# A change to a kernel

A Trainium2 kernel in raw Bass. Each change is traced through the code before it is run; then its result is given, and at the end why.

## The inputs

From the reference program:

~~~python
D_MODEL = 1024
BATCH = 1
SEQ = 512
DEPTH = 1
DEC_BATCH = 8
DEC_SEQ = 4
PAST_LEN = 4096
PAGE_SIZE = 128
RWKV_HEADS = 8
RWKV_HEAD_DIM = 64
RWKV_WIDTH = RWKV_HEADS * RWKV_HEAD_DIM
LORA_W = 64
LORA_A = 64
LORA_V = 32
LORA_G = 128
RWKV_SPLITS = (RWKV_WIDTH, 2 * RWKV_WIDTH, 3 * RWKV_WIDTH, 3 * RWKV_WIDTH + LORA_W, 3 * RWKV_WIDTH + LORA_W + LORA_A)
RWKV_COLS = 3 * RWKV_WIDTH + LORA_W + LORA_A + LORA_G
GN_EPS = RWKV_HEAD_DIM * 1e-5
CONV_WIDTH = 31
CONV_CH = 512
CONV_BUF = CONV_WIDTH - 1
N_MEM = 256
MEM_HEADS = 4
MEM_HEAD_DIM = 128
MEM_WIDTH = MEM_HEADS * MEM_HEAD_DIM
N_BRANCH = 3
OFF_GLU = RWKV_COLS
OFF_Q = OFF_GLU + 2 * CONV_CH
OFF_GATE = OFF_Q + MEM_WIDTH
IN_COLS = OFF_GATE + N_BRANCH * D_MODEL
N_EXPERTS = 128
TOP_K = 8
D_EXPERT = 256
D_SHARED = 256
ROUTED_SCALE = 2.5
MOE_BLOCK = 64
LN_EPS = 1e-5
ALPHA = (2 * DEPTH) ** 0.25
BETA = (8 * DEPTH) ** -0.25
kernel_name = 'rwkv7_conformer_memattn_moe_deepnorm_step'
~~~

The reference program's inputs, by name, type and shape:

~~~text
x_prompt: float32 [1, 512, 1024]
x_sample: float32 [8, 4, 1024]
state_wkv: float32 [1, 8, 8, 64, 64]
state_shift: float32 [1, 8, 1024]
state_conv: float32 [1, 8, 30, 512]
cache_mem_k: float32 [1, 8, 256, 4, 128]
cache_mem_v: float32 [1, 8, 256, 4, 128]
mem_prompt: float32 [1, 256, 1024]
w_in: float32 [1, 1024, 6400]
w_in_vmix: float32 [0, 1024, 32]
mu_shift: float32 [1, 1792]
mu_vmix: float32 [0, 32]
w0: float32 [1, 512]
w_up: float32 [1, 64, 512]
a0: float32 [1, 512]
a_up: float32 [1, 64, 512]
v0: float32 [0, 512]
v_up: float32 [0, 32, 512]
g_up: float32 [1, 128, 512]
k_k: float32 [1, 512]
k_a: float32 [1, 512]
r_k: float32 [1, 8, 64]
lnx_g: float32 [1, 512]
lnx_b: float32 [1, 512]
w_o_a: float32 [1, 512, 1024]
conv_w: float32 [1, 31, 512]
conv_b: float32 [1, 512]
cn_g: float32 [1, 512]
cn_b: float32 [1, 512]
w_o_b: float32 [1, 512, 1024]
w_mem_kv: float32 [1, 1024, 1024]
w_o_c: float32 [1, 512, 1024]
w_out: float32 [1, 1024, 1024]
ln1_g: float32 [1, 1024]
ln1_b: float32 [1, 1024]
ln2_g: float32 [1, 1024]
ln2_b: float32 [1, 1024]
w_router: float32 [1, 1024, 128]
b_router: float32 [1, 128]
w_e1: float32 [1, 128, 1024, 256]
w_e3: float32 [1, 128, 1024, 256]
w_e2: float32 [1, 128, 256, 1024]
w_s1: float32 [1, 1024, 256]
w_s3: float32 [1, 1024, 256]
w_s2: float32 [1, 256, 1024]
~~~

## The kernel

This version passes the check below. Parts that the changes do not touch are left out, as marked.

~~~python
from contextlib import ExitStack
import concourse.bass as bass
from concourse import mybir
F32 = mybir.dt.float32
U32 = mybir.dt.uint32
I32 = mybir.dt.int32
ALU = mybir.AluOpType
ACT = mybir.ActivationFunctionType
AX = mybir.AxisListType
ds = bass.ds
P = 128
D = 1024
KD = D // P
SEQ, BS, TS = 512, 8, 4
SB = TS + 1
NS = BS * SB
NT = SEQ + NS
HALF = NT // 2
W = 512
# ... lines 20 to 32 left out
NE, TOPK, DE = 128, 8, 256
# ... lines 34 to 38 left out
SLOTS = 64
FAR = 8192.0
TILES = [(i * P, P) for i in range(SEQ // P)] + [(SEQ, NS)]
NTT = len(TILES)
# ... lines 43 to 49 left out
ARENA = 50688
WEXP = 6 * 1024
# ... lines 52 to 63 left out
O_TOP = ARENA - 2 * WEXP
# ... lines 65 to 73 left out
        self.ident = self.sb("ident", [P, P])
# ... lines 75 to 81 left out
        self.slot = self.sb("slot", [P, 2 * SLOTS])
        self.half = self.sb("half", [P, 1])
# ... lines 84 to 89 left out
        self.index = self.sb("index", [P, 4, 2], U32)
        self.ps = [ctx.enter_context(nc.psum_tensor(f"bank{i}", [P, 512], F32)) for i in range(8)]
    def sb(self, name, shape, dt=F32):
        return self.ctx.enter_context(self.nc.sbuf_tensor(name, shape, dt))
    def sem(self, name):
        if name not in self.sems:
            self.sems[name] = self.nc.alloc_semaphore(name=name)
        return self.sems[name]
# ... lines 98 to 105 left out
    def at(self, offset, *shape):
        n = 1
        for s in shape:
            n *= s
        assert offset + n <= ARENA
        v = self.arena[:, offset:offset + n]
        if len(shape) == 2:
            return v.rearrange("p (a b) -> p a b", a=shape[0])
        if len(shape) == 3:
            return v.rearrange("p (a b c) -> p a b c", a=shape[0], b=shape[1])
        if len(shape) == 4:
            return v.rearrange("p (a b c d) -> p a b c d", a=shape[0], b=shape[1], c=shape[2])
        return v
def sample_cols(ap):
    return ap.rearrange("p (b s) -> p b s", s=SB)[:, :, 1:SB]
def stage_load(nc, m, io):
# ... lines 122 to 132 left out
    s_t, s_e = m.sem("turned"), m.sem("turned_copied")
# ... lines 134 to 145 left out
    with nc.Block() as block:
# ... lines 147 to 212 left out
        def _(pe):
            pe.wait_ge(s_const, 1)
            for g, (sem, val, n, sources, _) in enumerate(groups):
# ... lines 216 to 221 left out
                last.then_inc(s_t, 1)
        @block.vector
        def _(dve):
            for g, (_, _, n, sources, out) in enumerate(groups):
                dve.wait_ge(s_t, g + 1)
                src = m.ps[g % 8][:, 0:n * len(sources)]
                if len(out.shape) == 3:
                    src = src.rearrange("p (k n) -> p k n", n=n)
                if len(out.shape) == 4:
                    src = src.rearrange("p (k b i) -> p k b i", k=KW, b=BS // 2)
# ... lines 232 to 235 left out
                dve.tensor_copy(out, src).then_inc(s_e, 1)
            dve.wait_ge(s_e, len(groups))
            dve.memset(proj[:, :, 0:1], 0.0)
def stage_project(nc, m, io):
# ... lines 240 to 254 left out
    with nc.Block() as block:
        @block.sync
        def _(sp):
            def load(n, col):
                sp.dma_start(wbuf[:, n % 2], w_in[:, :, ds(col, P)]).then_inc(s_w[n % 2], 16)
            load(0, OFF_GLU)
            load(1, OFF_GLU + P)
            for t0, tn, col in ((2, N_GLU - 2, OFF_GLU + 2 * P), (T_RW, N_RW, 0), (T_Q, N_Q, OFF_Q)):
                with sp.Fori(0, tn // 2) as i:
                    for u in range(2):
                        sp.wait_ge(s_mm, 2 * i + t0 + u - 1)
                        sp.dma_start(wbuf[:, u], w_in[:, :, ds((2 * i + u) * P + col, P)]).then_inc(s_w[u], 16)
# ... lines 267 to 319 left out
        def _(act):
            act.sem_inc(s_free, 2)
            def copy_tiles(first, count, func):
                with act.Fori(0, count // 2) as i:
                    for u in range(2):
                        act.wait_ge(s_mm, 2 * i + first + u + 1)
# ... lines 326 to 328 left out
                        act.wait_ge(s_ev, 2 * i + first + u + 1)
                        act.sem_inc(s_free, 1)
# ... lines 331 to 335 left out
            act.activation(last_rows[0:BS * TS, 1, :], m.ps[5][0:BS * TS, :], ACT.Copy).then_inc(s_gc, 1)
            for g in range(4):
                act.wait_ge(m.sem("mem_turned"), g + 1)
                act.activation(memT[:, 4 * (g % 2):4 * (g % 2) + 4, (g // 2) * P:(g // 2 + 1) * P],
                               m.ps[g][:, :].rearrange("p (k n) -> p k n", k=4), ACT.Copy).then_inc(m.sem("memT_ready"), 1)
            for half in range(2):
                act.wait_ge(m.sem("mem_weights_used"), 2 * half + 2)
# ... lines 343 to 392 left out
def stage_prepare(nc, m, io):
# ... lines 394 to 397 left out
    up, down, before = m.at(O_UP, KW, SEQ), m.at(O_DOWN, KW, SEQ), m.at(O_BEFORE, KW, NT)
# ... lines 399 to 402 left out
    rows = m.at(O_TOP + KW * NT + KW * NS, 6, W)
    sem = m.sem
    s_w, s_in = sem("lora_weights"), sem("lora_inputs")
    s_mm, s_ev = sem("prepare_product"), sem("prepare_copied")
    halves = [(h * HALF, (h + 1) * HALF) for h in range(2)]
    with nc.Block() as block:
        @block.sync
        def _(sp):
# ... lines 411 to 414 left out
            for q in range(6):
                sp.dma_start(io["sample_vectors"][:, :, q, :].rearrange("h r i -> r h i"),
                             rows[0:NS, q, :].rearrange("r (h i) -> r h i", i=HD)).then_inc(sem("sample_vectors_out"), 16)
            sp.wait_ge(sem("sample_vectors_out"), 96)
        @block.tensor
        def _(pe):
# ... lines 421 to 426 left out
            pe.wait_ge(s_in, 1)
# ... lines 428 to 448 left out
        def _(act):
            act.activation(proj[0:64, T_WA, 1:PW], proj[0:64, T_WA, 1:PW], ACT.Tanh)
            act.activation(proj[:, T_G, 1:PW], proj[:, T_G, 1:PW], ACT.Sigmoid).then_inc(s_in, 1)
            g = 0
            for j in range(KW):
                for out, func, vec in ((rate, ACT.Sigmoid, V_W0), (agate, ACT.Sigmoid, V_A0), (outg, ACT.Copy, None)):
                    act.wait_ge(s_mm, g + 1)
                    for h, (a, b) in enumerate(halves):
                        src = m.ps[2 * (g % 4) + h][:, 0:HALF]
# ... lines 458 to 468 left out
            act.activation(decay_s, rate[:, :, SEQ:NT], ACT.Exp, scale=-1.0).then_inc(sem("sample_decay"), 1)
# ... lines 470 to 472 left out
            for q in range(6):
                act.wait_ge(sem("sample_rows"), q + 1)
                act.activation(rows[0:NS, q, :], m.ps[q][0:NS, :], ACT.Copy).then_inc(sem("sample_rows_copied"), 1)
        @block.vector
        def _(dve):
# ... lines 478 to 497 left out
            dve.sem_inc(sem("key_sums"), 1)
# ... lines 499 to 523 left out
def stage_wkv(nc, m, io):
# ... lines 525 to 528 left out
    up, down, before = m.at(O_UP, KW, SEQ), m.at(O_DOWN, KW, SEQ), m.at(O_BEFORE, KW, NT)
# ... lines 530 to 549 left out
    sem = m.sem
# ... lines 551 to 554 left out
    s_y, s_yd, s_yt, s_yc = sem("y_done"), sem("y_spread"), sem("y_turned"), sem("y_copied")
# ... lines 556 to 570 left out
    with nc.Block() as block:
# ... lines 572 to 583 left out
        def _(pool):
# ... lines 585 to 595 left out
            def sample_step(t):
# ... lines 597 to 599 left out
                for g in range(4):
                    rows = slice(8 * g, 8 * g + 8)
# ... lines 602 to 630 left out
        def _(pe):
            def chunk(n, u, more):
                pe.wait_ge(s_bd, n + 1)
                pe.wait_ge(s_v, n + 1)
                for p in range(KW):
# ... lines 636 to 642 left out
                    pe.transpose(b(p)[:, 320:448], bd_b[u][:, p, :], m.ident[:, :]).then_inc(s_gram, 1)
# ... lines 644 to 671 left out
                for p in range(KW):
                    pe.wait_ge(s_sac, 4 * n + p + 1)
                    pe.matmul(b(p)[:, 0:64], nr[:, p, 1, :], sa[:, p, :], start=False, stop=True).then_inc(s_y, 1)
# ... lines 675 to 686 left out
        def _(act):
# ... lines 688 to 692 left out
            def chunk(n, u, more):
                if more:
                    values(n + 1, 1 - u)
                for p in range(KW):
                    act.wait_ge(s_kr, 4 * n + p + 1)
                    act.activation(vb[:, p, :], b(p)[:, 256:448], ACT.Copy).then_inc(s_vb, 1)
# ... lines 699 to 703 left out
                for p in range(KW):
                    act.wait_ge(s_u, 4 * n + p + 1)
                    act.activation(rhs[:, p, :], a(p)[:, 0:64], ACT.Copy, scale=-1.0).then_inc(s_un, 1)
                for p in range(KW):
                    act.wait_ge(s_sa, 4 * n + p + 1)
                    act.activation(sa[:, p, :], a(p)[:, 64:128], ACT.Copy).then_inc(s_sac, 1)
                for p in range(KW):
                    act.wait_ge(s_y, 4 * n + p + 1)
                    act.activation(ydiag[0:HD, p, 0:HD], b(p)[0:HD, 0:64], ACT.Copy)
                    act.activation(ydiag[HD:P, p, HD:P], b(p)[HD:P, 0:64], ACT.Copy).then_inc(s_yd, 1)
                for p in range(KW):
                    act.wait_ge(s_yt, 4 * n + p + 1)
                    act.activation(yout[:, p, ds(n * CH, CH)], b(p)[:, 64:128], ACT.Copy).then_inc(s_yc, 1)
            act.sem_inc(s_yc, 4)
# ... lines 718 to 721 left out
            act.activation(sout[0:HD].rearrange("p a b -> p (a b)"), m.ps[0][0:HD, :], ACT.Copy).then_inc(sem("state_rows"), 1)
# ... lines 723 to 727 left out
        def _(dve):
# ... lines 729 to 737 left out
            def chunk(n, u, more):
                for p in range(KW):
# ... lines 740 to 744 left out
                    dve.tensor_tensor(rinv[:, p, :], m.ident[:], nr[:, p, 0, :], ALU.subtract).then_inc(s_mask, 1)
# ... lines 746 to 761 left out
            dve.sem_inc(s_sd, 4)
# ... lines 763 to 771 left out
def stage_attend(nc, m, io):
# ... lines 773 to 796 left out
    SCALE = float(P) ** -0.5
    sem = m.sem
    R32 = HD // 2
    with nc.Block() as block:
# ... lines 801 to 913 left out
        def _(act):
# ... lines 915 to 918 left out
            def key_cacheT(b):
                act.wait_ge(sem("key_cache_turned"), b + 1)
                for g in range(2):
                    act.activation(kcT[b % 2][:, 2 * g:2 * g + 2, :], m.ps[g][:, :].rearrange("p (k n) -> p k n", k=2),
                                   ACT.Copy).then_inc(sem("key_cacheT_ready"), 1)
            def sample_exp(b):
                act.wait_ge(sem("sample_maxima"), b + 1)
                act.activation(sprob[:, b, :], m.ps[7][:, (b % 2) * NM:(b % 2 + 1) * NM], ACT.Exp, bias=sneg[:, b:b + 1],
                               scale=SCALE, accum_out=ssum[:, b:b + 1]).then_inc(sem("sprob_raw"), 1)
            for h in range(MH):
                key_cacheT(2 * h)
                act.wait_ge(sem("maxima"), h + 1)
                for i in range(4):
                    last = act.activation(probs[:, i, :], m.ps[2 + i // 2][:, (i % 2) * NM:(i % 2 + 1) * NM], ACT.Exp,
                                          bias=stats[:, i:i + 1], scale=SCALE, accum_out=stats[:, 8 + i:9 + i])
# ... lines 934 to 937 left out
                for t in range(MT):
                    act.activation(probsT[:, t, :], m.ps[4 + t][:, :], ACT.Copy).then_inc(sem("probsT_ready"), 1)
                act.wait_ge(sem("att_done"), h + 1)
                act.activation(att[:, h, 0:SEQ], m.ps[6][:, :], ACT.Copy).then_inc(sem("att_copied"), 1)
                sample_exp(2 * h + 1)
            for g in range(2):
                act.wait_ge(sem("sprob_turned"), g + 1)
                act.activation(sprobT[:, 2 * g:2 * g + 2].rearrange("p b t n -> p (b t n)"), m.ps[2 + g][:, :], ACT.Copy)\
                   .then_inc(sem("sprobT_ready"), 1)
            for g in range(2):
                act.wait_ge(sem("sample_att"), g + 1)
                act.activation(srows[:, 4 * g:4 * g + 4, :].rearrange("p b d -> p (b d)"), m.ps[g][:, :], ACT.Copy)\
                   .then_inc(sem("sample_att_copied"), 1)
            act.wait_ge(sem("att_zeroed"), 1)
            for g in range(2):
                act.wait_ge(sem("sample_att_turned"), g + 1)
                at = SEQ + 4 * SB * g
                for h in range(MH):
                    act.activation(sample_cols(att[:, h, at:at + 4 * SB]),
                                   m.ps[6 + g][:, :].rearrange("p (b c) -> p b c", b=4)[:, :, (h + 1) * WIN - TS:(h + 1) * WIN],
                                   ACT.Copy)
# ... lines 959 to 1003 left out
                                       m.ps[0][:, j * 32:(j + 1) * 32].rearrange("p (b t) -> p b t", b=BS))
O_GW = O_PROJ + T_K * PW
O_OW = O_GW + 2 * D
O_GATE = O_OW + 2 * W
O_GTMP = O_GATE + 2 * NT
# ... lines 1009 to 1020 stand in the diff
    bonus, outg = m.at(O_AGATE, KW, NT), m.at(O_OUTG, KW, NT)
    order = ((2, "w_o_c", m.at(O_ATT, KW, NT)), (1, "w_o_b", conv), (0, "w_o_a", yv))
    gw = [m.at(O_GW + u * D, KD, P) for u in range(2)]
    ow = [m.at(O_OW + u * W, KW, P) for u in range(2)]
    gate, gtmp = m.at(O_GATE, 2, NT), m.at(O_GTMP, NT)
# ... lines 1026 to 1029 left out
    wout, ws = m.at(O_WOUT, KD, D), m.at(O_WS, 2, KD, DE)
    w_in = io["w_in"][0].rearrange("(k p) n -> p k n", p=P)
    sem = m.sem
# ... lines 1033 to 1036 left out
    with nc.Block() as block:
        @block.sync
        def _(sp):
            def load(x, u, tile):
                b, name, _ = order[x]
                w_o = io[name][0].rearrange("(k p) n -> p k n", p=P)
                sp.dma_start(gw[u], w_in[:, :, ds(tile * P + OFF_GATE + b * D, P)]).then_inc(sem(f"branch_weights_{u}"), 16)
                sp.dma_start(ow[u], w_o[:, :, ds(tile * P, P)]).then_inc(sem(f"branch_weights_{u}"), 16)
            for x in range(3):
                if x == 0:
                    load(0, 0, 0)
                    load(0, 1, 1)
# ... lines 1049 to 1052 left out
                if x == 2:
                    for y, name in enumerate(("w_s1", "w_s3")):
                        sp.dma_start(ws[:, y], io[name][0].rearrange("(k p) n -> p k n", p=P)).then_inc(sem("shared_loaded"), 16)
                with sp.Fori(1 if x == 0 else 0, I) as i:
                    for u in range(2):
                        sp.wait_ge(s_o, 8 * x + 2 * i + u - 1)
                        load(x, u, 2 * i + u)
        @block.tensor
        def _(pe):
# ... lines 1062 to 1074 left out
            def head_sums(src):
                for j in range(KW):
                    for h in range(2):
                        mm = pe.matmul(m.ps[2 * j + h][:, 0:HALF], m.heads[:, :], src[:, j, h * HALF:(h + 1) * HALF],
                                       start=True, stop=True)
                mm.then_inc(s_ns, 1)
            def channel_sums(src):
                for h in range(2):
                    for j in range(KW):
                        mm = pe.matmul(m.ps[h][:, 0:HALF], m.ones[:, :], src[:, j, h * HALF:(h + 1) * HALF],
# ... lines 1085 to 1108 left out
        def _(act):
# ... lines 1110 to 1139 left out
            for j in range(KW):
                last = act.activation(conv[:, j, :], conv[:, j, :], ACT.Silu, scale=m.vec[:, V_CG + j:V_CG + j + 1],
                                      bias=m.vec[:, V_CBB + j:V_CBB + j + 1])
            last.then_inc(sem("conv_ready"), 1)
            for x in (1, 2):
                with act.Fori(0, I) as i:
# ... lines 1146 to 1148 left out
        def _(dve):
            def step(x, i, u):
                s = 8 * x + 2 * i + u
                dst = merged[:, ds(2 * i + u, 1), :].rearrange("p a n -> p (a n)")
                dve.wait_ge(s_sig, s + 1)
                dve.wait_ge(s_o, s + 1)
                for h in range(2):
                    cols = slice(h * HALF, (h + 1) * HALF)
# ... lines 1157 to 1160 left out
                dve.sem_inc(s_free, 1)
# ... lines 1162 to 1164 left out
            dve.sem_inc(s_free, 2)
# ... lines 1166 to 1185 left out
            with dve.Fori(0, I) as i:
                for u in range(2):
                    step(1, i, u)
                    y, dev = yv[:, ds(i, 1), :], ysq[:, ds(i, 1), :]
# ... lines 1190 to 1194 left out
                    else:
                        dve.tensor_scalar(y, y, m.vec[:, ds(i + V_LG, 1)], m.vec[:, ds(i + V_LB, 1)], ALU.mult, ALU.add)
                        dve.drain()
                        dve.tensor_tensor(y, y, bonus[:, ds(i, 1), :], ALU.add)
                        dve.drain()
                        dve.tensor_tensor(y, y, outg[:, ds(i, 1), :], ALU.mult)
                        dve.drain()
            dve.sem_inc(sem("rwkv_ready"), 1)
            with dve.Fori(0, I) as i:
                for u in range(2):
                    step(2, i, u)
O_WOUT = O_TOP
O_WS = O_WOUT + KD * D
assert O_WS + 2 * KD * DE <= ARENA
# ... lines 1209 to 1211 left out
assert O_LNP + 2 * D <= O_RATE
O_JUNK = O_RATE
O_W2S = O_RATE + D
O_WR = O_W2S + 2 * D
O_BR = O_WR + D
O_MSTAT = O_BR + NE
assert O_MSTAT + 64 <= O_MERGED
O_HT = O_MERGED + KD * NT
# ... lines 1220 to 1227 stand in the diff
O_ROUTE = (O_MERGED + 4 * NT, O_JUNK, O_WR)
assert O_SCORE >= 2 * WEXP and O_XMORE[2] + D <= O_MERGED and O_XMORE[1] + D <= O_TOP
assert O_ROUTE[0] + 3 * NTT * NE + 8 * NTT + 32 <= O_MERGED + KD * NT and O_WEXP[3] + WEXP <= O_ROWS
ABSENT = 4096.0
MAX_ROUNDS = (BS * TS + SEQ + SLOTS - 1) // SLOTS
def stage_mix(nc, m, io):
# ... lines 1234 to 1236 left out
    ws = m.at(O_WS, 2, KD, DE)
    sact = m.at(O_MERGED, 2, NT)
    ssil = m.at(O_MERGED + 2 * NT, 2, NT)
    stats, score = m.at(O_MSTAT, NTT, 8), m.at(O_SCORE, NTT, NE)
    xin = [xr[:, 0, :], xr[:, 1, :], *(m.at(o, D) for o in O_XMORE)]
    place, info, bias = m.at(O_PLACE, NTT, NEP), m.at(O_INFO, NTT, NEP, 3), m.at(O_BR, NE)
# ... lines 1243 to 1246 left out
    sem = m.sem
    s_z, s_mean, s_sq = sem("z_product"), sem("z_mean"), sem("z_squares")
    s_var, s_dev, s_h, s_zf = sem("z_variance"), sem("z_deviation"), sem("h_rows_ready"), sem("z_banks_read")
    s_ht, s_hc, s_rt, s_rc = sem("h_turned"), sem("h_turned_copied"), sem("router_done"), sem("router_copied")
    with nc.Block() as block:
        @block.sync
        def _(sp):
            sp.dma_start(wr, io["w_router"][0].rearrange("(k p) n -> p k n", p=P)).then_inc(sem("router_loaded"), 16)
            sp.dma_start(w2s, io["w_s2"][0].rearrange("(k p) n -> p k n", p=P)).then_inc(sem("shared_loaded"), 16)
# ... lines 1256 to 1268 stand in the diff
            sp.wait_ge(sem("residual_out"), 16 * NTT)
            sp.wait_ge(sem("h_rows_out_0"), 48)
            sp.wait_ge(sem("h_rows_out_1"), 32)
        @block.gpsimd
        def _(pool):
            pool.memset(score[:, NTT - 1, :], 1.0).then_inc(sem("score_zeroed"), 1)
            for x, name in enumerate(("ln1_g", "ln1_b")):
                pool.dma_start(lnp[:, x, :], io[name][0:1, :].to_broadcast([P, D]))\
                    .then_inc(sem("ln1_loaded"), 16)
            for i, (c0, n) in enumerate(TILES[:-1]):
# ... lines 1279 to 1282 left out
            for i, (c0, n) in enumerate(TILES):
# ... lines 1284 to 1286 left out
        def _(pe):
# ... lines 1288 to 1296 left out
            def turn(i):
                c0, n = TILES[i]
                pe.wait_ge(s_h, i + 1)
                if i >= 1:
                    pe.wait_ge(s_hc, i)
                for k in range(KD):
                    mm = pe.transpose(m.ps[4 + k // 4][:, (k % 4) * n:(k % 4 + 1) * n], z[0:n, i % 2, k * P:(k + 1) * P],
                                      m.ident[0:n, 0:n])
                mm.then_inc(s_ht, 1)
            def route(i):
                c0, n = TILES[i]
                pe.wait_ge(s_hc, i + 1)
# ... lines 1309 to 1316 left out
            for i in range(NTT):
                if i + 1 < NTT:
                    product(i + 1)
                turn(i)
# ... lines 1321 to 1339 left out
            for i, (c0, n) in enumerate(TILES):
# ... lines 1341 to 1348 left out
        def _(act):
            def copy_turned(i):
                c0, n = TILES[i]
                act.wait_ge(s_ht, i + 1)
                for g in range(2):
                    last = act.activation(hT[:, 4 * g:4 * g + 4, c0:c0 + n],
                                          m.ps[4 + g][:, 0:4 * n].rearrange("p (k n) -> p k n", k=4), ACT.Copy)
                last.then_inc(s_hc, 1)
                act.wait_ge(s_rt, i + 1)
                act.activation(score[0:n, i, :], m.ps[6][0:n, 0:NE], ACT.Copy).then_inc(s_rc, 1)
# ... lines 1359 to 1376 left out
        def _(dve):
            dve.wait_ge(sem("ln1_loaded"), 32)
            for i, (c0, n) in enumerate(TILES):
# ... lines 1380 to 1382 left out
                if i >= 2:
                    dve.wait_ge(sem(f"h_rows_out_{i % 2}"), 16 * (i // 2))
                    dve.wait_ge(s_ht, i - 1)
                    dve.wait_ge(sem("h_kept"), i - 1)
                for h in range(2):
                    cols = slice(h * 512, (h + 1) * 512)
# ... lines 1389 to 1430 left out
            den, scale = small[:, 0:NTT], small[:, 8:8 + NTT]
# ... lines 1432 to 1435 left out
            dve.reciprocal(scale, den)
            dve.drain()
            rows8 = small[:, 16:16 + NTT]
            dve.tensor_scalar(rows8, m.row[:, :], float(TOPK), -1.0 - FAR, ALU.mult, ALU.add)
            dve.memset(info[:, :, NE:NEP, :], 0.0)
            dve.memset(place[:, :, NE:NEP], ABSENT)
            dve.drain()
            for i in range(NTT):
                dve.tensor_scalar(info[:, i, 0:NE, 0], m.ones[:, :], m.row[:, i:i + 1], -FAR, ALU.mult, ALU.add)
                dve.tensor_scalar(info[:, i, 0:NE, 1], rank[:, i, :], rows8[:, i:i + 1], None, ALU.add)
                dve.tensor_scalar(info[:, i, 0:NE, 2], gated[:, i, :], scale[:, i:i + 1], None, ALU.mult)
# ... lines 1447 to 1449 left out
            dve.tensor_tensor(place[:, 0:4, 0:NE], m.ps[4][:, :].rearrange("p (a n) -> p a n", a=4), rest[:, 0:4, :], ALU.add)
            dve.tensor_tensor(place[:, 4, 0:NE], m.ps[5][:, 0:NE], rest[:, 4, :], ALU.add)
# ... lines 1452 to 1454 left out
            dve.tensor_scalar(top8[:, 0, 0:MAX_ROUNDS - 1], m.slot[:, 1:MAX_ROUNDS], float(SLOTS), most, ALU.mult, ALU.is_lt)
# ... lines 1456 to 1458 left out
            dve.tensor_scalar(m.rounds[:, :], more, 1.0, None, ALU.add)
            for i, (c0, n) in enumerate(TILES):
                if i == 0:
                    dve.wait_ge(sem("h_kept"), NTT)
                dve.wait_ge(sem("shared_rows"), i + 1)
                for h in range(2):
# ... lines 1465 to 1499 stand in the diff
        @block.sync
        def _(sp):
# ... lines 1502 to 1645 stand in the diff
O_RES = O_PART[-1] + TOPK * D
O_CSTAT = O_RES + NTT * D
ORDER = (0, 1, 2, 4, 3)
assert 3 * TOPK * D <= O_LN2 and O_CSTAT + 8 * NTT <= ARENA
def stage_combine(nc, m, io):
    part, z = [m.at(o, TOPK, D) for o in O_PART], m.at(O_RES, NTT, D)
    lnp, stats = m.at(O_LN2, 2, D), m.at(O_CSTAT, NTT, 8)
    sem = m.sem
    s_sum, s_sq, s_var, s_dev, s_y = (sem(f"final_{x}") for x in ("sum", "squares", "variance", "deviation", "rows"))
    with nc.Block() as block:
        @block.sync
        def _(sp):
            routed = io["routed_rows"].rearrange("(t k) d -> t k d", k=TOPK)
            for i in ORDER:
                c0, n = TILES[i]
                if i < NTT - 1:
                    for k in range(0, TOPK, 4):
# ... lines 1663 to 1669 left out
            for at, i in enumerate(ORDER):
                c0, n = TILES[i]
                sp.wait_ge(s_y, at + 1)
# ... lines 1673 to 1679 left out
        def _(pool):
            pool.memset(part[NTT - 1][0:NS, :, :], 0.0).then_inc(sem("rows_cleared"), 1)
            for i in ORDER:
                n = TILES[i][1]
                rows = part[i][0:n, 4:8, :].rearrange("p k d -> p (k d)")
                pool.wait_ge(sem(f"parts_loaded_{i}"), 16 * (3 if i < NTT - 1 else 1 + TS))
                pool.drain()
                pool.tensor_tensor(rows[:, 0:2 * D], rows[:, 0:2 * D], rows[:, 2 * D:4 * D], ALU.add)
                pool.drain()
                pool.tensor_tensor(rows[:, 0:D], rows[:, 0:D], rows[:, D:2 * D], ALU.add).then_inc(sem("high_ranks_summed"), 1)
        @block.scalar
        def _(act):
            for at, i in enumerate(ORDER):
# ... lines 1693 to 1697 left out
                act.activation(st[:, 4:5], st[:, 2:3], ACT.Sqrt, scale=1.0 / D, bias=m.eps[0:n, 1:2]).then_inc(s_dev, 1)
                act.wait_ge(s_var, at + 1)
                act.activation(zi, zi, ACT.Identity, scale=st[:, 5:6], bias=st[:, 6:7]).then_inc(sem("final_normed"), 1)
        @block.vector
        def _(dve):
            def total(at, i, n):
                zi, st, rows = z[0:n, i, :], stats[0:n, i, :], part[i][0:n, :, :].rearrange("p k d -> p (k d)")
                dve.wait_ge(sem(f"parts_loaded_{i}"), 16 * (3 if i < NTT - 1 else 1 + TS))
                for width in (2 * D, D):
                    dve.tensor_tensor(rows[:, 0:width], rows[:, 0:width], rows[:, width:2 * width], ALU.add)
                    dve.drain()
                dve.tensor_tensor(zi, zi, rows[:, 0:D], ALU.add)
                dve.wait_ge(sem("high_ranks_summed"), at + 1)
                dve.drain()
                dve.scalar_tensor_tensor(out=zi, in0=zi, scalar=1.0, in1=rows[:, 4 * D:5 * D], op0=ALU.mult, op1=ALU.add,
# ... lines 1713 to 1715 left out
            def scale(at, i, n):
# ... lines 1717 to 1721 left out
            def affine(at, i, n):
# ... lines 1723 to 1728 left out
                dve.tensor_tensor(zi, zi, lnp[0:n, 1, :], ALU.add).then_inc(s_y, 1)
            for at, i in enumerate(ORDER):
# ... lines 1731 to 1733 left out
                scale(at, i, TILES[i][1])
# ... lines 1735 to 1737 left out
SHAPES = {
# ... lines 1739 to 1745 left out
    "w_router": (1, D, NE), "b_router": (1, NE), "w_e1": (1, NE, D, DE), "w_e3": (1, NE, D, DE),
    "w_e2": (1, NE, DE, D), "w_s1": (1, D, DE), "w_s3": (1, D, DE), "w_s2": (1, DE, D),
# ... lines 1748 to 1753 left out
def build(nc):
    io = {n: nc.dram_tensor(f"in_{n}", s, F32, kind="ExternalInput").ap() for n, s in SHAPES.items()}
    io |= {n: nc.dram_tensor(n, s, F32, kind="ExternalOutput").ap() for n, s in OUTPUTS}
    io["sample_vectors"] = nc.dram_tensor("sample_vectors", (8, NS, 6, HD), F32, kind="Internal").ap()
    io["sample_y"] = nc.dram_tensor("sample_y", (2, 8, BS, TS, HD // 2), F32, kind="Internal").ap()
# ... lines 1759 to 1765 stand in the diff
            stage(nc, m, io)
            if stage is stage_wkv:
                m.recycle(WKV_ONLY)
def kernel(**inputs):
    import numpy as np
# ... lines 1771 to 1777 left out
~~~

## The check

Each version is built for the chip and then run in the instruction-level simulator with its race detector on. The run must end, and the outputs must be finite and agree with the reference within bounds. A version can fail by a data race, a semaphore race, a deadlock, NaN or inf, wrong values, a read of memory that it has not written, or a refusal by the build. The simulator fills memory that was never written with NaN and refuses most reads of bytes that still belong to an earlier tile.

## Change 1, to the kernel above

~~~diff
--- before.py
+++ after.py
@@ -1009,12 +1009,18 @@
 assert O_GTMP + NT <= O_PROJ + (T_Q + N_Q) * PW
 O_MERGED = O_KKEY
 assert O_MERGED + KD * NT <= O_EXT
-def prefetch_expert(sp, m, io, e, buf, at, sem):
-    w = m.at(at, 3, 2 * D)
-    for x, name in enumerate(("w_e1", "w_e3", "w_e2")):
-        c = KD if x < 2 else 2
-        src = io[name][0][ds(e, 1)].rearrange("e (p c) n -> p (e c n)", c=c)
-        sp.dma_start(w[:, x, :], src).then_inc(sem(f"expert_weights_{buf}"), 16)
+def load_w13(sp, m, io, e, buf, sem):
+    w = m.at(O_WEXP[buf], 3, 2 * D)
+    for x, name in enumerate(("w_e1", "w_e3")):
+        src = io[name][0][ds(e, 1)].rearrange("e (p c) n -> p (e c n)", c=KD)
+        sp.dma_start(w[:, x, :], src).then_inc(sem, 16)
+def load_w2(sp, m, io, e, buf, sem):
+    w = m.at(O_WEXP[buf], 3, 2 * D)
+    src = io["w_e2"][0][ds(e, 1)].rearrange("e (p c) n -> p (e c n)", c=2)
+    sp.dma_start(w[:, 2, :], src).then_inc(sem, 16)
+def prefetch_expert(sp, m, io, e):
+    load_w13(sp, m, io, e, e, m.sem(f"expert_w13_{e // 2}"))
+    load_w2(sp, m, io, e, e, m.sem(f"expert_w2_{e // 2}"))
 def stage_merge(nc, m, io):
     xT, proj = m.at(O_XT, KD, NT), m.at(O_PROJ, N_PROJ, PW)
     yv, conv = proj[:, T_R:T_R + KW, 1:PW], m.at(O_CONV, KW, NT)
@@ -1220,8 +1226,8 @@
 assert O_HT + KD * NT <= O_TOP
 O_SCORE = O_MSTAT + 64
 O_WEXP = (O_TOP, O_TOP + WEXP, 0, WEXP)
-AHEAD = 3
-NEP = NE + AHEAD
+AHEAD = 2
+NEP = NE + 2 * AHEAD
 O_PLACE = O_SCORE + NTT * NE
 O_INFO = O_HT + KD * NT
 O_XMORE = (O_INFO + NTT * NEP * 3, O_INFO + NTT * NEP * 3 + D, O_PLACE + NTT * NEP)
@@ -1256,13 +1262,13 @@
             sp.dma_start(bias, io["b_router"][0:1, :].to_broadcast([P, NE])).then_inc(sem("router_bias_loaded"), 16)
             sp.wait_ge(sem("x_again_1"), 16)
             for e in (2, 3):
-                prefetch_expert(sp, m, io, e, e, O_WEXP[e], sem)
+                prefetch_expert(sp, m, io, e)
             for i, (c0, n) in enumerate(TILES):
                 sp.wait_ge(s_h, i + 1)
                 sp.dma_start(io["h_rows"][c0:c0 + n, :], z[0:n, i % 2, :]).then_inc(sem(f"h_rows_out_{i % 2}"), 16)
-            prefetch_expert(sp, m, io, 0, 0, O_WEXP[0], sem)
+            prefetch_expert(sp, m, io, 0)
             sp.wait_ge(sem("shared_hidden"), 4)
-            prefetch_expert(sp, m, io, 1, 1, O_WEXP[1], sem)
+            prefetch_expert(sp, m, io, 1)
             for i, (c0, n) in enumerate(TILES):
                 sp.wait_ge(sem("shared_rows_added"), i + 1)
                 sp.dma_start(io["residual"][c0:c0 + n, :], xin[i][0:n, :]).then_inc(sem("residual_out"), 16)
@@ -1465,35 +1471,40 @@
                     cols = slice(h * 512, (h + 1) * 512)
                     last = dve.tensor_tensor(xin[i][0:n, cols], xin[i][0:n, cols], m.ps[2 * (i % 2) + h][0:n, :], ALU.add)
                 last.then_inc(sem("shared_rows_added"), 1)
+NP = NE // 2
 O_XG = 2 * WEXP
-assert O_XG + 4 * D <= O_SCORE
+assert O_XG + 2 * D <= O_SCORE
 O_LN2 = 24 * 1024
 assert O_PLACE + NTT * NEP <= O_LN2 and O_LN2 + 2 * D <= O_TOP
 O_XTE = O_LN2 + 2 * D
-O_YG = O_XTE + 2 * KD * SLOTS
-O_OH = O_YG + D
-O_HE = O_OH + 2 * NTT * 2 * SLOTS
-O_SE = O_HE + 2 * 2 * SLOTS
-O_SI = O_SE + 2 * 2 * SLOTS
-assert O_SI + 4 * 3 <= O_INFO and O_INFO + NTT * NEP * 3 <= O_TOP
+O_YG = O_XTE + 2 * KD * P
+O_OH = O_YG + 2 * D
+O_HE = O_OH + 2 * NTT * P
+O_SE = O_HE + DE
+O_HTE = O_SE + DE
+O_GATES = O_HTE + DE
+assert O_GATES + 4 <= O_INFO and O_INFO + NTT * NEP * 3 <= O_TOP
 def stage_experts(nc, m, io):
     place, info = m.at(O_PLACE, NTT, NEP), m.at(O_INFO, NTT, NEP, 3)
-    xg, yg = m.at(O_XG, 4, D), m.at(O_YG, 2, D // 2)
-    xt, onehot = m.at(O_XTE, 2, KD, SLOTS), m.at(O_OH, 2, NTT, 2 * SLOTS)
-    hid, sil, slots = m.at(O_HE, 2, 2, SLOTS), m.at(O_SE, 2, 2 * SLOTS), m.at(O_SI, 4, 3)
+    xg, yg = m.at(O_XG, 2, D), m.at(O_YG, 2, D)
+    xt, onehot = m.at(O_XTE, 2, KD, P), m.at(O_OH, 2, NTT, 2, SLOTS)
+    hid, sil, hidT, gates = m.at(O_HE, DE), m.at(O_SE, DE), m.at(O_HTE, 2, P), m.at(O_GATES, 4)
     weights = [m.at(o, 3, 2 * D) for o in O_WEXP]
-    w1 = [w[:, 0, :].rearrange("p (c n) -> p c n", c=KD) for w in weights]
-    w3 = [w[:, 1, :].rearrange("p (c n) -> p c n", c=KD) for w in weights]
+    w13 = [w[:, 0:2, :].rearrange("p x (c n) -> p x c n", c=KD) for w in weights]
     w2 = [w[:, 2, :].rearrange("p (c n) -> p c n", c=2) for w in weights]
     sem = m.sem
     s_oh, s_slot, s_idx = sem("one_hot_ready"), sem("slots_found"), sem("slot_indices_ready")
-    s_in = [sem(f"rows_gathered_{u}") for u in range(4)]
-    gathers = [(NEP - u + 3) // 4 for u in range(4)]
-    s_out = [sem(f"rows_scattered_{u}") for u in range(2)]
-    s_t, s_xt = sem("expert_rows_turned"), sem("expert_rows_copied")
-    s_gu, s_sil, s_hid, s_y = sem("expert_products"), sem("expert_silu"), sem("expert_hidden"), sem("expert_output")
+    s_in = [sem(f"rows_gathered_{v}") for v in range(2)]
+    s_out = [sem(f"rows_scattered_{v}") for v in range(2)]
+    s_t, s_xt = sem("pair_rows_turned"), sem("pair_rows_copied")
+    s_gu, s_sil, s_hid = sem("pair_products"), sem("pair_silu"), sem("pair_hidden")
+    s_ht, s_hc, s_y = sem("hidden_turned"), sem("hidden_copied"), sem("pair_output")
     s_yv, s_ya = sem("output_scaled_vector"), sem("output_scaled_scalar")
+    s_w13 = [sem(f"expert_w13_{v}") for v in range(2)]
+    s_w2 = [sem(f"expert_w2_{v}") for v in range(2)]
+    NQ = NP + AHEAD
     S = SLOTS
+    p_slot, p_turn, p_gu, p_ht, p_y = m.ps[0], m.ps[1:3], m.ps[3], m.ps[4], m.ps[5:7]
     def rounds(eng):
         return eng.value_load(m.rounds[0:1, 0:1], min_val=1, max_val=MAX_ROUNDS)
     with nc.Block() as block:
@@ -1502,144 +1513,153 @@
             count = rounds(sp)
             for x, name in enumerate(("ln2_g", "ln2_b")):
                 sp.dma_start(m.at(O_LN2, 2, D)[:, x, :], io[name][0:1, :].to_broadcast([P, D])).then_inc(sem("ln2_loaded"), 16)
-            def load(r, first, u, e):
-                sp.wait_ge(s_y, NE * r + first + u + 1)
-                prefetch_expert(sp, m, io, e, u, O_WEXP[u], sem)
+            def load(r, done, v, e):
+                sp.wait_ge(s_gu, NP * r + done + 1)
+                for t in range(2):
+                    load_w13(sp, m, io, e + t, 2 * v + t, s_w13[v])
+                sp.wait_ge(s_y, NP * r + done + 1)
+                for t in range(2):
+                    load_w2(sp, m, io, e + t, 2 * v + t, s_w2[v])
             with sp.Fori(0, count) as r:
-                with sp.Fori(0, NE // 4 - 1) as i:
-                    for u in range(4):
-                        load(r, 4 * i, u, 4 * i + 4 + u)
+                with sp.Fori(0, NP // 2 - 1) as i:
+                    for v in range(2):
+                        load(r, 2 * i + v, v, 4 * i + 4 + 2 * v)
                 with sp.If(r < count - 1):
-                    for u in range(4):
-                        load(r, NE - 4, u, u)
+                    for v in range(2):
+                        load(r, NP - 2 + v, v, 2 * v)
         @block.gpsimd
         def _(pool):
             count = rounds(pool)
-            for u in range(4):
-                pool.dma_start(xg[0:S, u, :], io["h_rows"][0:S, :]).then_inc(s_out[u % 2], 16)
-            for u in range(2):
-                pool.wait_ge(s_out[u], 32)
-            def gather(r, n, u):
-                pool.wait_ge(s_idx, NEP * r + n + 2)
+            for v in range(2):
+                pool.dma_start(xg[:, v, :], io["h_rows"][0:P, :]).then_inc(s_out[v], 16)
+            for v in range(2):
+                pool.wait_ge(s_out[v], 16)
+            def gather(r, n, v, w):
+                pool.wait_ge(s_idx, NQ * r + n + 2)
+                pool.wait_ge(s_t, (NP + 1) * r + n + 1)
                 pool.sem_inc(sem("gathers_begun"), 1)
-                pool.indirect_dma_start(xg[0:S, u, :], None, io["h_rows"][:, :],
-                                        bass.IndirectOffsetOnAxis(ap=m.index[0:S, u, 0:1], axis=0),
-                                        bounds_check=NT - 1, oob_is_err=False).then_inc(s_in[u], 16)
+                pool.indirect_dma_start(xg[:, v, :], None, io["h_rows"][:, :],
+                                        bass.IndirectOffsetOnAxis(ap=m.index[:, w, 0:1], axis=0),
+                                        bounds_check=NT - 1, oob_is_err=False).then_inc(s_in[v], 16)
+            pool.sem_inc(s_t, 2)
             with pool.Fori(0, count) as r:
                 for n in range(AHEAD):
-                    gather(r, n, n)
-                with pool.Fori(0, NE // 4) as i:
+                    gather(r, n, n, n)
+                with pool.Fori(0, NP // 4) as i:
                     for u in range(4):
                         n = 4 * i + u
-                        gather(r, n + AHEAD, (u + AHEAD) % 4)
-                        pool.wait_ge(s_yv, NE * r + n + 3)
-                        pool.wait_ge(s_ya, NE * r + n + 3)
+                        gather(r, n + AHEAD, u % 2, (u + AHEAD) % 4)
+                        pool.wait_ge(s_yv, NP * r + n + 2)
+                        pool.wait_ge(s_ya, NP * r + n + 2)
                         pool.sem_inc(sem("scatters_begun"), 1)
-                        pool.indirect_dma_start(io["routed_halves"][:, :],
+                        pool.indirect_dma_start(io["routed_rows"][:, :],
                                                 bass.IndirectOffsetOnAxis(ap=m.index[:, u, 1:2], axis=0),
                                                 yg[:, u % 2, :], None,
-                                                bounds_check=2 * NT * TOPK - 1, oob_is_err=False).then_inc(s_out[u % 2], 16)
+                                                bounds_check=NT * TOPK - 1, oob_is_err=False).then_inc(s_out[u % 2], 16)
         @block.tensor
         def _(pe):
             count = rounds(pe)
-            def find_slots(r, n, u):
-                pe.wait_ge(s_oh, NEP * r + n + 1)
-                pe.wait_ge(s_idx, NEP * r + n + 1)
+            def find_slots(r, n, v):
+                pe.wait_ge(s_oh, NQ * r + n + 1)
+                pe.wait_ge(s_idx, NQ * r + n + 1)
                 for i in range(NTT):
-                    mm = pe.matmul(m.ps[0][:, 0:3], onehot[:, u % 2, i, :],
-                                   info[:, i, ds(n, 1), :], start=(i == 0), stop=(i == NTT - 1))
+                    mm = pe.matmul(p_slot[:, 0:6], onehot[:, v, i].rearrange("p e s -> p (e s)"),
+                                   info[:, i, ds(2 * n, 2), :].rearrange("p e x -> p (e x)"), start=(i == 0), stop=(i == NTT - 1))
                 mm.then_inc(s_slot, 1)
-            def turn(u):
+            def turn(v):
                 for c in range(KD):
-                    mm = pe.transpose(m.ps[1][:, c * S:(c + 1) * S], xg[0:S, u % 4, c::KD], m.ident[0:S, 0:S])
+                    mm = pe.transpose(p_turn[c // 4][:, (c % 4) * P:(c % 4 + 1) * P], xg[:, v, c::KD], m.ident[:, :])
                 mm.then_inc(s_t, 1)
             with pe.Fori(0, count) as r:
-                find_slots(r, 0, 0)
-                find_slots(r, 1, 1)
-                pe.wait_ge(s_in[0], 16 * gathers[0] * r + 16)
-                pe.wait_ge(s_xt, (NE + 1) * r + 1)
-                find_slots(r, 2, 2)
+                for n in range(AHEAD):
+                    find_slots(r, n, n)
+                pe.wait_ge(s_in[0], 16 * (NQ // 2) * r + 16)
+                pe.wait_ge(s_xt, (NP + 1) * r + 1)
                 turn(0)
-                with pe.Fori(0, NE // 4) as i:
-                    for u in range(4):
-                        n = 4 * i + u
-                        prod = m.ps[2 + u % 2]
-                        pe.wait_ge(sem(f"expert_weights_{u}"), (48 * NE // 4) * r + 48 * i + 48)
-                        pe.wait_ge(s_xt, (NE + 1) * r + n + 2)
-                        for x, w in enumerate((w1[u], w3[u])):
-                            for j in range(2):
-                                q = 2 * x + j
-                                for c in range(KD):
-                                    mm = pe.matmul(prod[:, q * S:(q + 1) * S], w[:, c, j::2], xt[:, u % 2, c, :],
-                                                   start=(c == 0), stop=(c == KD - 1))
+                with pe.Fori(0, NP // 2) as i:
+                    for v in range(2):
+                        n = 2 * i + v
+                        pe.wait_ge(s_w13[v], (64 * NP // 2) * r + 64 * i + 64)
+                        pe.wait_ge(s_xt, (NP + 1) * r + n + 2)
+                        for c in range(KD):
+                            for t in range(2):
+                                mm = pe.matmul(p_gu[t * S:(t + 1) * S, :], xt[:, v, c, t * S:(t + 1) * S],
+                                               w13[2 * v + t][:, :, c, :], start=(c == 0), stop=(c == KD - 1))
                         mm.then_inc(s_gu, 1)
-                        pe.wait_ge(s_in[(u + 1) % 4], 16 * gathers[(u + 1) % 4] * r + 16 * i + 16 * ((u + 1) // 4) + 16)
-                        find_slots(r, n + AHEAD, u + AHEAD)
-                        turn(u + 1)
-                        pe.wait_ge(s_hid, NE * r + n + 1)
-                        pe.wait_ge(s_yv, NE * r + n + 1)
-                        pe.wait_ge(s_ya, NE * r + n + 1)
+                        pe.wait_ge(s_in[1 - v], 16 * (NQ // 2) * r + 16 * i + 16 * v + 16)
+                        turn(1 - v)
+                        pe.wait_ge(s_hid, NP * r + n + 1)
+                        for j in range(2):
+                            mm = pe.transpose(p_ht[:, j * P:(j + 1) * P], hid[:, j::2], m.ident[:, :])
+                        mm.then_inc(s_ht, 1)
+                        find_slots(r, n + AHEAD, v)
+                        pe.wait_ge(s_w2[v], (32 * NP // 2) * r + 32 * i + 32)
+                        pe.wait_ge(s_hc, NP * r + n + 1)
+                        pe.wait_ge(s_yv, NP * r + n + 1)
+                        pe.wait_ge(s_ya, NP * r + n + 1)
                         for j in range(2):
                             for h in range(2):
-                                mm = pe.matmul(m.ps[4 + 2 * (u % 2) + h][h * S:(h + 1) * S, :], hid[:, u % 2, j, :],
-                                               w2[u][:, j, h * 512:(h + 1) * 512], start=(j == 0), stop=(j == 1))
+                                for t in range(2):
+                                    mm = pe.matmul(p_y[h][t * S:(t + 1) * S, :], hidT[:, j, t * S:(t + 1) * S],
+                                                   w2[2 * v + t][:, j, h * 512:(h + 1) * 512], start=(j == 0), stop=(j == 1))
                         mm.then_inc(s_y, 1)
         @block.scalar
         def _(act):
             count = rounds(act)
-            act.sem_inc(s_ya, 2)
+            act.sem_inc(s_ya, 1)
             act.sem_inc(s_xt, 1)
-            def copy_turned(r, n, u):
-                act.wait_ge(s_t, (NE + 1) * r + n + 1)
-                act.activation(xt[:, u % 2, :, :], m.ps[1][:, :].rearrange("p (c s) -> p c s", c=KD), ACT.Copy)\
-                   .then_inc(s_xt, 1)
+            def copy_turned(r, n, v):
+                act.wait_ge(s_t, (NP + 1) * r + n + 3)
+                for g in range(2):
+                    last = act.activation(xt[:, v, 4 * g:4 * g + 4, :], p_turn[g][:, :].rearrange("p (c s) -> p c s", c=4), ACT.Copy)
+                last.then_inc(s_xt, 1)
             with act.Fori(0, count) as r:
                 copy_turned(r, 0, 0)
-                with act.Fori(0, NE // 4) as i:
+                with act.Fori(0, NP // 4) as i:
                     for u in range(4):
                         n = 4 * i + u
-                        act.wait_ge(s_gu, NE * r + n + 1)
-                        act.activation(sil[:, u % 2, :], m.ps[2 + u % 2][:, 0:2 * S], ACT.Silu).then_inc(s_sil, 1)
-                        copy_turned(r, n + 1, u + 1)
-                        act.wait_ge(s_y, NE * r + n + 1)
-                        act.wait_ge(s_out[u % 2], (16 * NE // 2) * r + 32 * i + 16 * (u // 2) + 32)
-                        act.activation(yg[S:P, u % 2, :], m.ps[5 + 2 * (u % 2)][S:P, :], ACT.Copy,
-                                       scale=slots[S:P, u, 2:3]).then_inc(s_ya, 1)
+                        act.wait_ge(s_gu, NP * r + n + 1)
+                        act.activation(sil, p_gu[:, 0:DE], ACT.Silu).then_inc(s_sil, 1)
+                        copy_turned(r, n + 1, 1 - u % 2)
+                        act.wait_ge(s_y, NP * r + n + 1)
+                        act.wait_ge(s_out[u % 2], (16 * NP // 2) * r + 32 * i + 16 * (u // 2) + 16)
+                        act.activation(yg[:, u % 2, 512:D], p_y[1][:, :], ACT.Copy, scale=gates[:, u:u + 1]).then_inc(s_ya, 1)
         @block.vector
         def _(dve):
             count = rounds(dve)
-            dve.sem_inc(s_yv, 2)
+            dve.sem_inc(s_yv, 1)
             dve.sem_inc(s_idx, 1)
-            def one_hot(n, u):
-                for i in range(NTT):
-                    last = dve.tensor_scalar(onehot[:, u % 2, i, :], m.slot[:, :], place[:, i, ds(n, 1)], None, ALU.is_equal)
-                last.then_inc(s_oh, 1)
-            def slots_out(r, n, u):
-                dve.wait_ge(s_slot, NEP * r + n + 1)
-                dve.tensor_copy(slots[:, u, :], m.ps[0][:, 0:3])
-                dve.tensor_scalar(m.index[0:S, u, 0:1], m.ps[0][0:S, 0:1], FAR, None, ALU.add).then_inc(s_idx, 1)
+            slot5 = m.slot[:, 0:S].rearrange("p (a e s) -> p a e s", a=1, e=1).to_broadcast([P, NTT, 2, S])
+            def one_hot(n, v):
+                at = place[:, :, ds(2 * n, 2)].rearrange("p a (e o) -> p a e o", o=1).to_broadcast([P, NTT, 2, S])
+                dve.tensor_tensor(onehot[:, v], slot5, at, ALU.is_equal).then_inc(s_oh, 1)
+            def slots_out(r, n, w):
+                dve.wait_ge(s_slot, NQ * r + n + 1)
+                for t in range(2):
+                    rows = slice(t * S, (t + 1) * S)
+                    dve.tensor_copy(gates[rows, w:w + 1], p_slot[rows, 3 * t + 2:3 * t + 3])
+                    last = dve.tensor_scalar(m.index[rows, w, :], p_slot[rows, 3 * t:3 * t + 2], FAR, None, ALU.add)
+                last.then_inc(s_idx, 1)
             with dve.Fori(0, count) as r:
                 for n in range(AHEAD):
                     one_hot(n, n)
                     slots_out(r, n, n)
-                with dve.Fori(0, NE // 4) as i:
+                with dve.Fori(0, NP // 4) as i:
                     for u in range(4):
                         n = 4 * i + u
-                        one_hot(n + AHEAD, u + AHEAD)
-                        dve.wait_ge(s_sil, NE * r + n + 1)
-                        dve.tensor_tensor(hid[:, u % 2, :, :].rearrange("p j s -> p (j s)"), m.ps[2 + u % 2][:, 2 * S:4 * S],
-                                          sil[:, u % 2, :], ALU.mult).then_inc(s_hid, 1)
-                        dve.wait_ge(s_ya, NE * r + n + 2)
+                        one_hot(n + AHEAD, u % 2)
+                        dve.wait_ge(s_sil, NP * r + n + 1)
+                        dve.tensor_tensor(hid, p_gu[:, DE:2 * DE], sil, ALU.mult).then_inc(s_hid, 1)
+                        dve.wait_ge(s_ht, NP * r + n + 1)
+                        dve.tensor_copy(hidT.rearrange("p j s -> p (j s)"), p_ht[:, 0:2 * P]).then_inc(s_hc, 1)
+                        dve.wait_ge(s_out[u % 2], (16 * NP // 2) * r + 32 * i + 16 * (u // 2) + 16)
                         slots_out(r, n + AHEAD, (u + AHEAD) % 4)
-                        dve.wait_ge(s_out[u % 2], (16 * NE // 2) * r + 32 * i + 16 * (u // 2) + 32)
-                        dve.tensor_scalar(m.index[:, u, 1:2], slots[:, u, 1:2], 2.0, m.half[:, 0:1], ALU.mult, ALU.add)
-                        dve.wait_ge(s_y, NE * r + n + 1)
-                        dve.tensor_scalar(yg[0:S, u % 2, :], m.ps[4 + 2 * (u % 2)][0:S, :], slots[0:S, u, 2:3], None, ALU.mult)\
+                        dve.wait_ge(s_y, NP * r + n + 1)
+                        dve.tensor_scalar(yg[:, u % 2, 0:512], p_y[0][:, :], gates[:, u:u + 1], None, ALU.mult)\
                            .then_inc(s_yv, 1)
-                for u in range(2):
-                    dve.wait_ge(s_out[u], (16 * NE // 2) * r + 16 * NE // 2 + 32)
-                for u in range(4):
-                    dve.wait_ge(s_in[u], 16 * gathers[u] * r + 16 * gathers[u])
+                for v in range(2):
+                    dve.wait_ge(s_out[v], (16 * NP // 2) * r + 16 * NP // 2 + 16)
+                    dve.wait_ge(s_in[v], 16 * (NQ // 2) * r + 16 * (NQ // 2))
                 dve.tensor_scalar(place, place, -float(S), None, ALU.add)
                 dve.drain()
 O_PART = [i * TOPK * D for i in range(3)] + [O_LN2 + 2 * D + i * TOPK * D for i in range(2)]
@@ -1759,7 +1779,6 @@
     io["h_rows"] = nc.dram_tensor("h_rows", (NT, D), F32, kind="Internal").ap()
     io["residual"] = nc.dram_tensor("residual", (NT, D), F32, kind="Internal").ap()
     io["routed_rows"] = nc.dram_tensor("routed_rows", (NT * TOPK, D), F32, kind="Internal").ap()
-    io["routed_halves"] = io["routed_rows"].rearrange("r (h d) -> (r h) d", h=2)
     with ExitStack() as ctx:
         m = Memory(nc, ctx)
         for stage in STAGES:
~~~

### Trace

1. Inventory of the diff, in order.
   - `prefetch_expert` splits into `load_w13` and `load_w2`, on semaphores `expert_w13_{v}` and `expert_w2_{v}`.
   - `AHEAD` goes 3→2 and `NEP` 131→132, which moves `O_INFO`'s end, `O_XMORE` and the pads.
   - The prefetch calls in `stage_mix` change.
   - The arena map of `stage_experts` changes: xg, yg, xt, onehot, hid, sil, hidT, gates.
   - Banks become p_slot=0, p_turn=1,2, p_gu=3, p_ht=4, p_y=5,6.
   - The five engine programs now work on pairs of experts.
   - `routed_halves` goes. Its only printed user, the old scatter, goes too.

2. Space. `O_XTE` = 24576+2048 = 26624, O_YG 28672, O_OH 30720, O_HE 32000, O_SE 32256, O_HTE 32512, O_GATES 32768, end 32772. The assert needs this ≤ `O_INFO` = O_KKEY+2·4416. The old end was 30476, so growth is 2296 words. `O_TOP` = 38400, and O_INFO+1980+2048 must fit under it, so O_INFO must lie in 32772..34372. O_KKEY is in left-out lines, so this assert stays unverified. `O_XMORE[2] + D <= O_MERGED` grows by 5 words: O_RATE+4096+192+640+660+1024 = O_RATE+6612. Three KW·NT arrays between RATE and KKEY would give 6624, but that layout is not printed either.

3. Weights. Experts 0,1 use `expert_w13_0`: 2 experts × 2 DMAs × 16 = 64, and w2 gets 32. PE waits 64i+64 and 32i+32, with round strides 2048 and 1024. SP loads 31 more pairs per v, plus one in the `If`, so 32×64 = 2048. `load(r, 2i+v, v, 4i+4+2v)` fills buffers 2v, 2v+1 for pair 2i+2+v, whose experts are 4i+4+2v and the next. The w13 overwrite waits on `s_gu` and the w2 overwrite on `s_y`, each after its reader. No two generations share a semaphore in flight, since s_gu(n) itself followed the full 64.

4. Gather indices. Does the one-hot for two experts give the right rows? Output row (e,s) against columns (e',x) is cross-wise. `slots_out` takes rows 64t..64t+63 from columns 3t..3t+2, the matching block. A found slot gives row−FAR+FAR. An empty one gives 8192, above 551 and 4415, so it is skipped. The scatter index is now 8·row+rank directly, matching `routed_rows`. The pads reach 2·65+1 = 131 < 132, with place 4096 and info 0.

5. `one_hot` operands: three free dimensions, 5×2×64, with steps (0,0,1) and (NEP,1,0), output contiguous. The Trainium skill's DVE state page describes three 3-D patterns for this layout, so three free dimensions fit. Both SBUF inputs start at partition 0, so no cross-quadrant pair arises.

6. `s_t` bookkeeping. Pool adds 2 before any gather, so turn k of round r leaves 65r+k+3. Gather N waits 65r+N+1, which is turn N−2: the last reader of xg[N%2]. N=2 waits 3 = turn 0. N=65 waits 65r+66 = turn 63. Round r+1, N=0 waits 65(r+1)+1, which is turn 63, yet turn 64 reads xg[0]. Is that a race? The same gather also waits `s_idx` ≥ 66(r+1)+2, which needs find_slots(r+1,0). PE issues that after turn 64, and the TensorE page has matmuls completing in program order. The first wait is loose and the second closes it. Gather 65, never turned, is covered by DVE's final wait for 528(r+1) on `s_in`.

7. `s_in`: 33 gathers per buffer and round. n=0 waits s_in[1] ≥ 16, n=1 waits s_in[0] ≥ 32, and n=63 waits 16·31+16+16 = 528. Gather N+2 is issued only after turn N, so completions do not mix.

8. xt and p_turn. `s_xt` starts at 1 and copy n gives 65r+n+2. The product of n waits exactly that, and turn(n+1) follows it on PE, so the turn banks are free. Copy n+1 into xt[(n+1)%2] follows ACT's wait on s_gu(n), later than product n−1.

9. Bank 3 is single now. ACT reads columns 0..255, then DVE reads 256..511 after `s_sil`. Product n+1 follows PE's `s_hid` wait for n, so no bank conflict. The interleaved t groups write partitions 0–63 and 64–127. The PSUM page makes zero regions per bank and quadrant, so neither start clears the other. p_y is likewise. The moving operand [128,2,256] against a [64,512] output has equal element counts; the old `info[:, i, ds(n, 1), :]` against a 2-D output had the same kind of dimension mismatch.

10. Data layout. `c::KD` puts d=8p+c on partition p, matching "(p c) n" of w1/w3. `hid[:, j::2]` gives f=2p+j, matching w2 with c=2. Transposes are 128×128 with the full identity.

11. hid, sil, hidT and bank 4 are single. sil(n+1) follows product n+1, after s_hid(n). hid(n+1) is written after DVE's s_ht(n) wait. hidT(n) is written after s_ht(n), later than output n−1 in PE order. Transposes n+1 into bank 4 follow the s_hc(n) wait.

12. Index and gates slot (n+2)%4 last served pair n−2. DVE waits `s_out` = 512r+32i+16(u//2)+16, so scatter n−2 has landed (n=2: 32, base 16 from the initial fill). Scatter n−2 waited on ya(n−2), so ACT has finished with those gates. Gather n−2 precedes turn n−2 and product n. The gates for n are visible before s_y(n), because find_slots(n+2) waits s_idx(n+1). That chain also orders DVE's own scalar read.

13. p_slot: find_slots(n) waits s_idx 66r+n+1, the evacuation of n−1. onehot[v] is rewritten only after slots_out(n) saw s_slot. yg[u%2] is guarded on both engines by the same s_out value.

14. Deadlock, trip n. PE needs gather n+1, issued in pool trip n−1, which needs slots_out(n+1) in DVE trip n−1, which needs scatter n−3. DVE trip n needs scatter n−2, which pool issues after gather n. ACT waits for turn n+1, which PE issues before waiting s_hid. Output n waits s_yv/s_ya ≥ 64r+n+1, with 1 preset. No cycle. At the round's end DVE waits 512r+528, all 32 scatters, before PE can see new one-hots.

15. Uninitialised rows. xg is filled on all 128 partitions in both buffers before use. Skipped rows stay finite with gate 0 and are not scattered.

16. Weighing. No ordering or value fault was found. What remains is the unseen O_KKEY, which decides the space asserts, and acceptance of the broadcast views. The riskiest new access is the gather into the two-deep xg, closed by `pool.wait_ge(s_t, (NP + 1) * r + n + 1)` together with the `s_idx` wait across rounds. The forecast is a pass.

Verdict before the run: it passes the check (chance of passing: 83 in 100).

### Result

The version passed the check. It also gave the right result on a Trainium2 chip.

## Why change 1 passed

A near version deadlocked:

~~~text
DeadlockException: Deadlock detected!
simulate(): machine quiescent with 32 timeline(s) still parked — deadlock:
  core 0 I-6363: parked on SemWait { wait: SyncWait { sync_type: semaphore, id: 250, ant_name: Some("slot_indices_ready"), wait_mode: sem_ge_reg, wait_value: None, wait_reg: Some("PE_tmp_6360") }, receive_overhead_ns: 29 }
  core 0 I-6655: parked on SemWait { wait: SyncWait { sync_type: semaphore, id: 255, ant_name: Some("pair_rows_turned"), wait_mode: sem_ge_reg, wait_value: None, wait_reg: Some("Activation_tmp_6652") }, receive_overhead_ns: 8 }
[cut]
~~~

From that version to this one (the hunks that bear on the fault; 3 others are left out):

~~~diff
--- before.py
+++ after.py
@@ -1531,11 +1531,12 @@
         def _(pool):
             count = rounds(pool)
-            pool.memset(xg, 0.0)
-            pool.drain()
             for v in range(2):
-                pool.sem_inc(s_out[v], 32)
+                pool.dma_start(xg[:, v, :], io["h_rows"][0:P, :]).then_inc(s_out[v], 16)
+            for v in range(2):
+                pool.wait_ge(s_out[v], 16)
             def gather(r, n, v, w):
-                pool.wait_ge(s_idx, NQ * r + n + 1)
-                pool.wait_ge(s_t, (NP + 1) * r + n - 1)
+                pool.wait_ge(s_idx, NQ * r + n + 2)
+                pool.wait_ge(s_t, (NP + 1) * r + n + 1)
+                pool.sem_inc(sem("gathers_begun"), 1)
                 pool.indirect_dma_start(xg[:, v, :], None, io["h_rows"][:, :],
                                         bass.IndirectOffsetOnAxis(ap=m.index[:, w, 0:1], axis=0),
@@ -1544,11 +1545,12 @@
             with pool.Fori(0, count) as r:
                 for n in range(AHEAD):
-                    gather(r, n + 2, n, n)
+                    gather(r, n, n, n)
                 with pool.Fori(0, NP // 4) as i:
                     for u in range(4):
                         n = 4 * i + u
-                        gather(r, n + AHEAD + 2, u % 2, (u + AHEAD) % 4)
+                        gather(r, n + AHEAD, u % 2, (u + AHEAD) % 4)
                         pool.wait_ge(s_yv, NP * r + n + 2)
                         pool.wait_ge(s_ya, NP * r + n + 2)
+                        pool.sem_inc(sem("scatters_begun"), 1)
                         pool.indirect_dma_start(io["routed_rows"][:, :],
                                                 bass.IndirectOffsetOnAxis(ap=m.index[:, u, 1:2], axis=0),
@@ -1560,5 +1562,5 @@
             def find_slots(r, n, v):
                 pe.wait_ge(s_oh, NQ * r + n + 1)
-                pe.wait_ge(s_idx, NQ * r + n + 2)
+                pe.wait_ge(s_idx, NQ * r + n + 1)
                 for i in range(NTT):
                     mm = pe.matmul(p_slot[:, 0:6], onehot[:, v, i].rearrange("p e s -> p (e s)"),
~~~

The change is easiest to break where PE and DVE take turns on bank 0. `find_slots` overwrites `p_slot`, and `slots_out` reads it and then raises `s_idx`. DVE presets that semaphore with `dve.sem_inc(s_idx, 1)`. The passing line `pe.wait_ge(s_idx, NQ * r + n + 1)` asks 1 for pair 0, so the preset meets it. For pair n it asks for the evacuation of n−1, which is what bank 0 needs.

The near version asked `n + 2`. Pair 0 then needed 2, but the second increment comes from `slots_out(0)`. That call waits for `s_slot` 1, which only `find_slots(0)` gives. The message shows PE parked on `slot_indices_ready`, and Activation parked on `pair_rows_turned` because `turn(0)` never ran. I-6363 is this first wait: PE cannot get past it, because `s_idx` stays at its preset 1. The register in the message only fits, since later waits with `r` use one too.

The near `gather` waits were also one pair too late in `s_idx`. Gather 1 needed 4, that is `slots_out(2)`, while PE issues `find_slots(2)` only after `turn(1)`, which needs gather 1. Repairing the PE wait alone would therefore leave a second cycle (not run). Passing, gather n asks `NQ * r + n + 2`, its own indices.

The deciding rule comes from the code: a wait must be met by the preset plus increments that do not depend on it.

The trace in hindsight. The forecast was right. Steps 13 and 14 decided it. Step 13 reads the `find_slots` wait as 66r+n+1, the evacuation of n−1, and step 14 follows gather n+1 back to `slots_out(n+1)` in the preceding DVE trip. Neither writes out the first trip of `s_idx`, where preset 1 meets wait 1, and that is where the near version stopped.

Steps 2 and 16 left open the place of `O_KKEY`, a left-out line, and the acceptance of the broadcast views in `one_hot`. The build and the pass settle both, and the chip run gave the right result.

To carry over. When the offsets of a semaphore handshake between two engines are rewritten, work out the first trip with the preset: the first wait must not need an increment that comes only after the work it guards. Do the same for each gather against the place where its indices are produced in the engine's issue order.
